# A change to a kernel

A Trainium2 kernel in raw Bass. Each change is traced through the code before it is run; then its result is given, and at the end why.

## The inputs

From the reference program:

~~~python
D_MODEL = 1024
BATCH = 1
SEQ = 2048
DEPTH = 1
CTX_LEN = 256
GRID_W = 64
MIX_W = D_MODEL
HEAD_DIM = 64
ATT_W = MIX_W // 2
HYENA_W = MIX_W - ATT_W
N_HEADS = ATT_W // HEAD_DIM
N_KV_HEADS = 2
GQA_GROUP = N_HEADS // N_KV_HEADS
KV_W = N_KV_HEADS * HEAD_DIM
ATT_SCALE = HEAD_DIM ** -0.5
WINDOW = 128
Q_BLOCK = 128
NEG_INF = -1e30
ROPE_THETA = 10000.0
ROPE_PAIRS = HEAD_DIM // 4
HYENA_ORDER = 2
HYENA_PROJ_W = (HYENA_ORDER + 1) * HYENA_W
HYENA_BANDS = 16
HYENA_EMB = 2 * HYENA_BANDS + 1
HYENA_FILTER_HIDDEN = 64
SHORT_CONV = 3
DECAY_TARGET = 1e-2
FAST_DECAY_PCT = 0.3
SLOW_DECAY_PCT = 1.5
K_OFF = ATT_W
V_OFF = ATT_W + KV_W
HY_OFF = ATT_W + 2 * KV_W
PROJ_W = HY_OFF + HYENA_PROJ_W
N_GROUPS = 4
EXPERTS_PER_GROUP = 8
N_EXPERTS = N_GROUPS * EXPERTS_PER_GROUP
EXPERT_HIDDEN = D_MODEL // 2
TOP_K = 2
MOE_BLOCK = 128
EPS = 1e-6
kernel_name = 'hymba_swa_hyena_hmoe_dit_block'
~~~

The reference program's inputs, by name, type and shape:

~~~text
x: float32 [1, 2048, 1024]
c: float32 [1, 1024]
ctx: float32 [1, 256, 1024]
c_ctx: float32 [1024]
ada_w: float32 [1, 1024, 6144]
ada_b: float32 [1, 6144]
norm1_w: float32 [1, 1024]
w_in: float32 [1, 1024, 2304]
q_norm_w: float32 [1, 64]
k_norm_w: float32 [1, 64]
attn_sink: float32 [1, 8]
hy_conv_w: float32 [1, 3, 1536]
hy_conv_b: float32 [1, 1536]
hy_w1: float32 [1, 33, 64]
hy_b1: float32 [1, 64]
hy_w2: float32 [1, 64, 64]
hy_b2: float32 [1, 64]
hy_w3: float32 [1, 64, 2048]
hy_sin_freq: float32 [1, 2, 64]
hy_skip: float32 [1, 2, 512]
group_norm_w: float32 [1, 1024]
w_out: float32 [1, 1024, 1024]
norm2_w: float32 [1, 1024]
router_g_w: float32 [1, 1024, 4]
router_g_b: float32 [1, 4]
router_e_w: float32 [1, 1024, 32]
router_e_b: float32 [1, 32]
exp_w1: float32 [1, 32, 1024, 512]
exp_w3: float32 [1, 32, 1024, 512]
exp_w2: float32 [1, 32, 512, 1024]
~~~

## The kernel

This version passes the check below. Parts that the changes do not touch are left out, as marked.

~~~python
from contextlib import ExitStack, contextmanager
import numpy as np
import concourse.bass as bass
from concourse import mybir
F32 = mybir.dt.float32
F32R = mybir.dt.float32r
I32 = mybir.dt.int32
U32 = mybir.dt.uint32
ALU = mybir.AluOpType
ACT = mybir.ActivationFunctionType
AX = mybir.AxisListType
P = 128
D = 1024
T = 2048
C = 256
KT = D // P
NT = T // P
# ... lines 18 to 21 left out
Q = 16
NE = 32
NG, EPG = 4, 8
FH = 512
# ... lines 26 to 28 left out
LANE = 128
NL = HW // LANE
NOWHERE = 4095
CAP = T
LOT = 32
# ... lines 34 to 132 left out
class Env:
    def __init__(self, nc, stack, inputs, debug=False):
        self.nc, self.stack, self.i, self.debug = nc, stack, inputs, debug
        self.sems = {}
    def sem(self, name):
        assert name not in self.sems
        self.sems[name] = self.nc.alloc_semaphore(name=name)
        return self.sems[name]
    def stage(self, clear):
        @contextmanager
        def scope():
            with ExitStack() as st:
                yield st
            if clear:
                self.nc.clear_and_free_semaphores(list(self.sems.values()))
                self.nc.all_engine_barrier(sem_only=True)
                self.sems = {}
        return scope()
    def sb(self, stack, name, shape, dt=F32):
        return stack.enter_context(self.nc.sbuf_tensor("sb_" + name, shape, dt))
    def ps(self, stack, name, shape, dt=F32):
        return stack.enter_context(self.nc.psum_tensor("ps_" + name, shape, dt))
# ... lines 155 to 157 left out
class Chain:
    def __init__(self, eng, sem):
        self.eng, self.sem, self.n = eng, sem, 0
# ... lines 161 to 164 left out
    def wait(self, n=None):
        self.eng.wait_ge(self.sem, self.n if n is None else n)
PW = 256
def stage12(e, g):
# ... lines 169 to 173 left out
    CHUNKS = T // 512
# ... lines 175 to 177 left out
    EX, EA = 8, 6
# ... lines 179 to 182 left out
    with e.stage(clear=False) as st:
# ... lines 184 to 249 left out
        scaled = e.sem("s1_rows_scaled")
# ... lines 251 to 287 left out
        block = st.enter_context(nc.Block(no_gpsimd_drain=True))
# ... lines 289 to 293 left out
        def _(sp):
# ... lines 295 to 300 left out
            def load_x(t):
                if t >= 2:
                    sp.wait_ge(scaled, t - 1)
# ... lines 304 to 358 left out
        def _(pe):
# ... lines 360 to 377 left out
            def turn(t):
                pe.wait_ge(scaled, t + 1)
                if t == 0:
                    pe.wait_ge(cols_ok, 2)
                else:
                    pe.wait_ge(x_a, t)
                    if t > EX:
                        pe.wait_ge(x_v, t - EX)
                for k in range(KT):
                    ins = pe.transpose(tp[:, k, :], xn[:, t % 2, k * P:(k + 1) * P], g.ident[:, :])
                ins.then_inc(x_t, 1)
# ... lines 389 to 456 left out
        def _(act):
# ... lines 458 to 485 left out
            def scale(t):
# ... lines 487 to 489 left out
                act.activation(xn[:, t % 2, :], xr[:, t % 2, :], ACT.Identity, scale=rs[:, t % 2, :]).then_inc(scaled, 1)
            def turned_copy(t):
                dst, at = x_tile(t)
                act.wait_ge(x_t, t + 1)
                first = 4 if t >= EX else 0
                act.copy(dst[:, first:KT, at:at + P], tp[:, first:KT, :]).then_inc(x_a, 1)
# ... lines 496 to 527 left out
            for s in range(N + 2):
# ... lines 529 to 551 left out
                if s == 30:
                    act.wait_ge(ld_win, 16)
                    act.wait_ge(scaled, NX)
# ... lines 555 to 564 left out
        def _(ve):
# ... lines 566 to 575 left out
            for first in range(0, 2 * CHUNKS, 2):
                pair, layer = (first, first + 1), first // CHUNKS
# ... lines 578 to 614 left out
            def scale(t):
# ... lines 616 to 618 left out
                ve.tensor_scalar(xn[:, t % 2, :], xr[:, t % 2, :], rs[:, t % 2, :], None, ALU.mult).then_inc(scaled, 1)
# ... lines 620 to 674 left out
        def _(pool):
# ... lines 676 to 686 left out
            def root(t):
                pool.wait_ge(summed, t + 1)
                if t >= 2:
                    pool.wait_ge(scaled, t - 1)
                pool.tensor_scalar(ss[:, t % 2, :], ss[:, t % 2, :], 1.0 / D, EPS, ALU.mult, ALU.add).then_inc(pol, 1)
# ... lines 692 to 700 left out
def stage3(e, g):
# ... lines 702 to 704 left out
    CH = T // 512
# ... lines 706 to 719 left out
    with e.stage(clear=False) as st:
# ... lines 721 to 730 left out
        table = g.fwd[:, :, :, :].rearrange("p q r k -> p (q r k)")
# ... lines 732 to 761 left out
        e.sems["last_spectra_stored"] = g.last_spectra
        block = st.enter_context(nc.Block(no_gpsimd_drain=True))
# ... lines 764 to 772 left out
        def _(sp):
# ... lines 774 to 810 left out
        def _(pe):
# ... lines 812 to 814 left out
            def product(job):
# ... lines 816 to 826 left out
                else:
                    _, high, low, _ = rows(n + 1)
# ... lines 829 to 835 left out
            def turn_values(job):
                kind, _, n = job
# ... lines 838 to 854 left out
            def turn(ct):
                pe.wait_ge(conv, ct + 1)
                for b in range(4):
                    if ct >= 1:
                        pe.wait_ge(z_cp, 4 * ct + b - 3)
                    for a in range(4):
                        ins = pe.transpose(ap[:, b, a * P:(a + 1) * P], y[:, 4 * b + a::Q], g.ident[:, :])
                    ins.then_inc(h_tr, 1)
# ... lines 863 to 879 left out
        def _(act):
            def weights_high(n):
                act.wait_ge(ldw[n % 2], 16 * ((n + 1) // 2))
                act.copy(wh[:, n % 2, :, :], w[:, n % 2, :, :]).then_inc(w_hi, 1)
            def modulate(n):
                x, _, _, a = rows(n)
# ... lines 886 to 889 left out
            def rows_high(n):
                x, high, _, _ = rows(n)
# ... lines 892 to 895 left out
            def weigh(n):
                kind, _, _ = qk[n]
# ... lines 898 to 957 left out
        def _(ve):
            ch = Chain(ve, dve)
            ve.memset(eps[:, :], EPS).then_inc(zeroed, 1)
            def modulate(n):
                x, _, _, a = rows(n)
# ... lines 963 to 966 left out
            def rows_low(n):
                x, high, low, _ = rows(n)
                ve.wait_ge(h_hi, n)
                ve.tensor_tensor(low, x, high.bitcast(F32), ALU.subtract).then_inc(lo, 1)
            def weights_low(n):
                ve.wait_ge(w_hi, n)
                ve.tensor_tensor(wl[:, n % 2, :, :], w[:, n % 2, :, :], wh[:, n % 2, :, :].bitcast(F32), ALU.subtract).then_inc(w_lo, 1)
            def rotate(n):
                kind, _, c = qk[n]
# ... lines 976 to 1031 left out
            for n in range(CH):
                first, last = max(n * 512 - 1, 0), T if n == CH - 1 else n * 512 + 511
# ... lines 1034 to 1044 left out
        def _(pool):
# ... lines 1046 to 1060 left out
def stage4(e, g):
# ... lines 1062 to 1080 left out
    with e.stage(clear=True) as st:
# ... lines 1082 to 1090 left out
        sp_ = e.sb(st, "sp", [P, 4, 32, 32])
# ... lines 1092 to 1113 left out
        e.sems["hyena_last_tile_stored"] = g.last_hyena_tile
        dve = e.sem("s4_dve")
        block = st.enter_context(nc.Block(no_gpsimd_drain=True))
# ... lines 1117 to 1122 left out
        def evacuated(eng, s, j, n):
            u = use_of[s, j, n]
            eng.wait_ge(r_act if uses[u] == "a" else r_dve, nth[u])
        @block.sync
        def _(sp):
# ... lines 1128 to 1183 left out
            sp.dma_start(g.wo[:, 0:KT // 2, :], i["w_out"][0, 0:D // 2].rearrange("(k p) n -> p k n", p=P)).then_inc(ld_att, 16)
# ... lines 1185 to 1190 left out
        def _(pe):
# ... lines 1192 to 1196 left out
            def first(j, n):
                l, o = jobs[j]
                if o == 0 and n == 0 and l >= 1:
                    pe.wait_ge(ld_z[l % 3], 16)
                if o == 1 and n % 2 == 0:
                    pe.wait_ge(z_ok, 4 * (j - 2) + n // 2 + 1)
                b = bank("I", j, n)
                for a in range(2):
                    ins = pe.matmul(rg[:, b, 256 * a:256 * a + 256], zr[l % 3][:, 2 * n + a, :],
                                    fwd[:, 2 * n + a, :, :].rearrange("p r k -> p (r k)"), start=True, stop=True)
                ins.then_inc(r_mm, 1)
# ... lines 1208 to 1336 left out
        def _(act):
# ... lines 1338 to 1343 left out
            def first(j, n):
                u = use_of["I", j, n]
                act.wait_ge(r_mm, u + 1)
                act.copy(sp_[:, :, 4 * n:4 * n + 4, :].rearrange("p s m g -> p m s g"),
                         rg[:, u % NB, :].rearrange("p (m s g) -> p m s g", m=4, s=4)).then_inc(r_act, 1)
# ... lines 1349 to 1387 left out
        def _(ve):
# ... lines 1389 to 1435 left out
        def _(pool):
# ... lines 1437 to 1451 left out
        self.half, self.par = half + off // 2, off % 2
# ... lines 1453 to 1455 left out
def wait(eng, sem, value):
    if not (isinstance(value, int) and value <= 0):
        eng.wait_ge(sem, value)
# ... lines 1459 to 1461 left out
def stage5(e, g):
    nc, i = e.nc, e.i
    KEYS = C + 3 * P
    with e.stage(clear=False) as st:
# ... lines 1466 to 1496 left out
        xr = [e.sb(st, f"xres{b}", [P, D]) for b in range(2)]
        x2 = [e.sb(st, f"x2_{b}", [P, D]) for b in range(2)]
        xn = [e.sb(st, f"xn2_{b}", [P, D]) for b in range(2)]
        h2T = e.sb(st, "h2T", [P, KT, P])
        lg = e.sb(st, "lg", [P, 2, NG + NE])
# ... lines 1502 to 1504 left out
        powers = e.sb(st, "powers", [P, 3])
        selg = e.sb(st, "selg", [P, NG, EPG])
# ... lines 1507 to 1515 stand in the diff
        M = e.ps(st, "M", [P, 2, 512])
        R = M[:, 1, 0:P]
# ... lines 1518 to 1525 left out
        e.sems["hyena_last_rows_gated_stored"] = g.last_gated
# ... lines 1527 to 1537 left out
        ex = e.sem("s5_exponentials")
# ... lines 1539 to 1542 left out
        pv = e.sem("s5_values_product")
# ... lines 1544 to 1567 left out
        sc = [e.sem(f"s5_records_scattered{b}") for b in range(2)]
        st_x = [e.sem(f"s5_rows_stored{b}") for b in range(2)]
        dve = e.sem("s5_dve")
        ps = e.sem("s5_pool")
        ld_h = [e.sem(f"s5_hyena_rows_loaded{b}") for b in range(2)]
        n2d = e.sem("s5_residual_variance_inverted")
        counted = e.sem("s5_rows_counted")
# ... lines 1575 to 1580 stand in the diff
        later = [
                  (upper[:, :], i["upper"]), (rank8[:, :], i["rank8"]), (slot0[:, :], i["slot0"]),
                  (token[:, :], i["token"]),
# ... lines 1584 to 1587 left out
                  (g1[:, :], g.gate_dram[0:D].partition_broadcast(P))]
        order = [4 * (p % 2) + p // 2 for p in range(NH)]
        turns = [(0, 1), (2,), (3,), (4,), (5, 6), (7,), (8,), (9,)]
        @block.sync
# ... lines 1592 to 1597 stand in the diff
                    row, quarters = gate_rows(g)
                    sp.dma_start(row, g.gate_dram[D:2 * D].partition_broadcast(P)).then_inc(ld_lead, 16)
                    for q in range(4):
                        sp.dma_start(quarters[q * (P // 4):(q + 1) * (P // 4), :],
                                     g.gate_dram[D + q * (D // 4):D + (q + 1) * (D // 4)].partition_broadcast(P // 4)).then_inc(ld_lead, 16)
# ... lines 1603 to 1610 left out
                if scores:
                    b = t.back(-1)
                    if b.n == 0:
                        sp.dma_start(wo[:, KT // 2:, :], i["w_out"][0, D // 2:].rearrange("(k p) n -> p k n", p=P)).then_inc(ld_wo, 16)
                        sp.wait_ge(g.last_gated, 16)
                if values:
                    wait(sp, res, t.n - 1)
                    sp.dma_start(xr[t.par][:, :], i["x"][0, bass.ds(t.n * P, P), :]).then_inc(ld_x[t.par], 16)
# ... lines 1619 to 1621 left out
                if route:
                    b = t.back(2)
                    sp.wait_ge(res, b.n + 1)
                    sp.dma_start(e.out[0, bass.ds(b.n * P, P), :], x2[b.par][:, :]).then_inc(st_x[b.par], 16)
                    sp.wait_ge(xnd, b.n + 1)
                    sp.dma_start(g.xn_dram[bass.ds(b.n * P, P), :], xn[b.par][:, :]).then_inc(st_x[b.par], 16)
                if t.n == 0:
                    queries()
                if scores:
                    b = t.back(-1)
                    wait(sp, t1, b.n - 1)
                    sp.dma_start(mix[b.par][:, 1, :], g.hyo_dram[bass.ds(b.n * P, P), :]).then_inc(ld_h[b.par], 16)
# ... lines 1634 to 1640 left out
            for b in range(2):
                sp.wait_ge(st_x[b], 32 * (NT // 2))
            sp.wait_ge(ld_lead, 16 * 10)
        @block.gpsimd
        def _(pool):
            carry = g.carry
            pool.memset(fill, NOWHERE).then_inc(setup, 1)
            pool.memset(carry[:, :], 0.0).then_inc(setup, 1)
# ... lines 1649 to 1651 left out
            pool.dma_start(g.table.rearrange("(p a) c -> p (a c)", p=P), fill).then_inc(filled, 16)
            pool.wait_ge(filled, 16)
            def do(ins):
                ins.then_inc(ps, 1)
                pool.wait_ge(ps, 1)
                pool.sem_clear(ps)
            def rsqrt(y, v, n):
                return pool.tensor_tensor(y, v, powers[:, 1:1 + n], ALU.pow)
            def step(t, scores, values, project, route, place):
                pl = t.back(3)
                b = pl.par
                def picks():
                    wait(pool, sc[b], 32 * pl.half)
# ... lines 1665 to 1667 left out
                    pool.wait_ge(rt1, pl.n + 1)
# ... lines 1669 to 1686 left out
                if place:
                    def weights():
                        pool.wait_ge(gex, pl.n + 1)
# ... lines 1690 to 1693 left out
                        do(pool.tensor_tensor(rec[:, b, 1, 1:2].bitcast(F32), rec[:, b, 0, 1:2].bitcast(F32), r4[:, b, 5:6],
                                              ALU.mult))
                    if pl.n == NT - 1:
                        pool.wait_ge(pxr, pl.n + 1)
                        pool.sem_inc(passed_p, 1)
                        do(pool.tensor_tensor(carry[:, :], pxs[:, 1, :], carry[:, :], ALU.add))
# ... lines 1700 to 1704 left out
                    else:
                        weights()
                        pool.wait_ge(pxr, pl.n + 1)
# ... lines 1708 to 1713 stand in the diff
                        do(pool.tensor_tensor(pos[:, :, :], pick[:, b, 0:2, :],
                                              pxs[:, 0:1, :].broadcast_to([P, 2, NE]), ALU.mult))
                        n = NE
# ... lines 1717 to 1719 left out
                        pool.tensor_copy(idx[:, b, :], pos[:, :, 0:1].rearrange("p a b -> p (a b)")).then_inc(rec_ok, 1)
                        pool.wait_ge(rec_ok, pl.n + 1)
                        pool.sem_inc(passed_p, 1)
                    for k in range(2):
                        pool.indirect_dma_start(g.table[0:NE * CAP, :],
# ... lines 1725 to 1730 stand in the diff
                    do(pool.tensor_scalar(nw[:, 1, :], ms[:, t.par, :], 1.0 / HW, EPS, ALU.mult, ALU.add))
                    rsqrt(nw[:, 0, :], nw[:, 1, :], 2).then_inc(mxr, 1)
            pipeline(pool, step)
            for b in range(2):
                pool.wait_ge(sc[b], 32 * (NT // 2 - b))
        @block.tensor
        def _(pe):
            pe.wait_ge(setup, 6)
            def step(t, scores, values, project, route, place):
                nx, pj, ro, pl = t.back(-1), t.back(1), t.back(2), t.back(3)
# ... lines 1741 to 1776 left out
                def tile_values(half, chunks=range(5)):
# ... lines 1778 to 1787 left out
                    if a == 4:
                        ins.then_inc(pv, 1)
# ... lines 1790 to 1803 left out
                def prefix():
                    pe.wait_ge(picked, pl.n + 1)
# ... lines 1806 to 1826 left out
                if t.n == NT:
# ... lines 1828 to 1834 left out
                    pe.wait_ge(pxr, pl.n + 1)
# ... lines 1836 to 1838 left out
                if t.n > NT:
# ... lines 1840 to 1842 left out
                    if route:
                        pe.wait_ge(pxr, pl.n + 1)
# ... lines 1845 to 1853 left out
                if place:
                    pe.wait_ge(pxr, pl.n + 1)
# ... lines 1856 to 1888 left out
        def _(act):
            def step(t, scores, values, project, route, place):
                nx, pj, ro, pl = t.back(-1), t.back(1), t.back(2), t.back(3)
# ... lines 1892 to 1908 left out
                def weights_high(k):
                    if k == KT // 2:
                        act.wait_ge(ld_wo, 16)
                    act.activation(woh[:, k, :], wo[:, k, :], ACT.Identity, scale=g.cols[:, C_GN + k:C_GN + k + 1])\
                       .then_inc(wo_hi, 1)
# ... lines 1914 to 1919 left out
                def square_rows():
                    act.wait_ge(res, ro.n + 1)
                    wait(act, sqa, min(ro.n + 2, NT) if isinstance(ro.n, int) else ro.n + 2)
                    wait(act, xnd, ro.n)
                    act.activation(xn[ro.par][:, :], x2[ro.par][:, :], ACT.Square, accum_out=n2[:, 3:4]).then_inc(sq2, 1)
                def weigh_groups():
                    act.wait_ge(picked, pl.n + 1)
                    act.activation(gexp[:, pl.par, :], lg[:, pl.par, 0:NG], ACT.Exp, bias=r4[:, pl.par, 0:1],
                                   accum_out=r4[:, pl.par, 4:5])
                    act.activation(r4[:, pl.par, 5:6], r4[:, pl.par, 3:4], ACT.Exp).then_inc(gex, 1)
# ... lines 1930 to 1970 left out
                if values:
                    act.wait_ge(pv, 2 * t.n + 2)
# ... lines 1973 to 1989 left out
        def _(ve):
# ... lines 1991 to 1993 left out
            def do(ins):
                ins.then_inc(dve, 1)
                ve.wait_ge(dve, 1)
                ve.sem_clear(dve)
            def step(t, scores, values, project, route, place):
                nx, pj, ro, pl = t.back(-1), t.back(1), t.back(2), t.back(3)
# ... lines 2000 to 2051 left out
                def read_prefix():
                    ve.wait_ge(px, pl.n + 1)
                    wait(ve, rec_ok, pl.n)
                    if pl.n == NT - 1:
                        ve.wait_ge(based, 1)
                        ve.sem_inc(passed, 1)
                        ve.tensor_copy(pxs[:, 1, :], Rt[:, 96:96 + NE]).then_inc(pxr, 1)
# ... lines 2059 to 2061 left out
                        ve.tensor_copy(idx[:, pl.par, :], selg[:, 0, 0:2]).then_inc(placed, 1)
                    else:
                        ve.tensor_copy(pxs[:, :, :], Rt[:, 64:64 + 2 * NE].rearrange("p (a b) -> p a b", a=2)).then_inc(pxr, 1)
# ... lines 2065 to 2074 left out
                def read_logits():
                    ve.wait_ge(rt, ro.n + 1)
                    wait(ve, rec_ok, ro.n - 1)
                    ve.tensor_tensor(lg[:, ro.par, :], Rt[:, 0:NG + NE], rb[:, :], ALU.add).then_inc(lgd, 1)
# ... lines 2079 to 2083 left out
                def first_half():
                    ve.wait_ge(ld_x[pj.par], 16 * (pj.half + 1))
                    wait(ve, st_x[pj.par], 32 * pj.half)
# ... lines 2087 to 2177 left out
def stage6(e, g):
    nc, i = e.nc, e.i
    FT = FH // P
    PARTS = 4
    GR = P // LOT
    FQ = 2 * FH // GR
    DQ = D // GR
    MANY = 1 + (T - P) // LOT
    TILES = NE + 2 * T // LOT
    SLOTS = TILES + MANY + 4
    SPLIT = 2
    with e.stage(clear=True) as st:
        raw13 = [g.lead[:, 0:2 * KT * FH].rearrange("p (m k f) -> p m k f", m=2, k=KT), g.raw13_1]
        w2 = g.w2
        e.sb(st, "raw13_room", [P, 2, KT, FH])
        for b in range(2):
# ... lines 2194 to 2199 stand in the diff
        info = g.info
        rec = e.sb(st, "brec", [P, SLOTS, 2], I32)
        quarter = e.sb(st, "quarter", [P, 1])
# ... lines 2203 to 2209 stand in the diff
        sg = e.sb(st, "sg", [P, FH])
        gT = e.sb(st, "gT", [P, FT - SPLIT, P])
        gTh = e.sb(st, "gTh", [P, SPLIT, P], F32R)
        gTl = e.sb(st, "gTl", [P, SPLIT, P], F32R)
        y = e.sb(st, "by", [P, D])
        lh = e.sb(st, "lot_hidden", [P, FQ])
        ls = e.sb(st, "lot_silu", [P, 2, 2 * LOT])
        lg = e.sb(st, "lot_gated", [P, 2, 2 * LOT])
# ... lines 2218 to 2229 left out
        rl = e.sem("s6_records_loaded")
        gat = e.sem("s6_rows_gathered")
        scat_l = e.sem("s6_lot_rows_added")
        scat_m = e.sem("s6_main_rows_added")
        tt = e.sem("s6_rows_turned")
        xf_v = e.sem("s6_turned_scaled_v")
        xf_a = e.sem("s6_turned_scaled_a")
# ... lines 2237 to 2246 left out
        y_ok = e.sem("s6_output_ready")
# ... lines 2248 to 2250 left out
        lsd = e.sem("s6_lot_silu")
        lgd = e.sem("s6_lot_gated")
        lym = e.sem("s6_lot_output_product")
# ... lines 2254 to 2260 stand in the diff
        passed = e.sem("s6_waits_passed")
        passed_s = e.sem("s6_waits_passed_by_sync")
        passed_t = e.sem("s6_waits_passed_by_tensor")
        passed_a = e.sem("s6_waits_passed_by_scalar")
        passed_v = e.sem("s6_waits_passed_by_vector")
        out_rows, xn_rows = e.out[0], g.xn_dram
        xn_quarters = g.xn_dram.rearrange("t (a d) -> (t a) d", a=GR)
        out_quarters = e.out[0].rearrange("t (a d) -> (t a) d", a=GR)
        block = st.enter_context(nc.Block(no_gpsimd_drain=True))
        def span(eng, ex):
            many = eng.value_load(info[0:1, 0, bass.ds(ex, 1)], min_val=1, max_val=MANY)
# ... lines 2272 to 2284 stand in the diff
            one(NE - 1, 1, NE // 2 - 1, True)
            return eng.value_load(info[0:1, 2, NE - 1:NE], min_val=0, max_val=TILES - NE) + NE
        def flat(t):
            return t.rearrange("p k f -> p (k f)")
        def piece(t, part):
            return flat(t)[:, part * (KT * FH // PARTS):(part + 1) * (KT * FH // PARTS)]
        def split2(t, f):
            return piece(t[0], PARTS - SPLIT + f)
        def gate(n):
            return rec[:, bass.ds(n, 1), 1:2].rearrange("p a b -> p (a b)").bitcast(F32)
        def load13(eng, ex, par, m):
            src = i[("exp_w1", "exp_w3")[m]][0, bass.ds(ex, 1)].rearrange("a (k p) f -> p (a k) f", p=P)
            eng.dma_start(raw13[par][:, m, :, :], src).then_inc(ldw13[m][par], 16)
        def load2(eng, ex, par):
            src = i["exp_w2"][0, bass.ds(ex, 1)].rearrange("a (k p) f -> p (a k) f", p=P)
            eng.dma_start(w2[par][:, :, :], src).then_inc(ldw2[par], 16)
# ... lines 2301 to 2307 stand in the diff
                    ve.wait_ge(hi[m], ex * PARTS + part + 1)
                    ve.tensor_tensor(piece(low[m], part), piece(raw13[par][:, m], part), piece(high[m], part).bitcast(F32),
                                     ALU.subtract).then_inc(lo[m], 1)
            def scaled(n):
                ve.wait_ge(tt, n + 1)
                for k in range(4):
                    ins = ve.tensor_scalar(xf[:, k, :], tpp[:, 0, k, :], g.scale2[:, k:k + 1],
                                           g.mods[:, 0, 24 + k:25 + k], ALU.mult, ALU.add)
                ins.then_inc(xf_v, 1)
            def rows_low(n):
                for h in range(2):
                    ks = slice(4 * h, 4 * h + 4)
                    ve.wait_ge(xhi[h], n + 1)
                    ve.tensor_tensor(flat(xl[:, ks, :]), flat(xf[:, ks, :]), flat(xh[:, ks, :]).bitcast(F32), ALU.subtract)\
                      .then_inc(xok[h], 1)
            def lot(n, x, ex, par, half, before):
                ve.wait_ge(lsd, x + 1)
                ve.sem_inc(passed_v, 1)
                ve.tensor_tensor(lg[:, :, :], ls[:, :, :], gp[:, 0, 0:FQ].rearrange("p (c t) -> p c t", c=2)[:, :, 2 * LOT:],
                                 ALU.mult).then_inc(lgd, 1)
                scaled(n + 1)
                rows_low(n + 1)
                ve.wait_ge(lym, x + 1)
                ve.wait_ge(scat_l, 16 * x + 16)
                ve.sem_inc(passed_v, 1)
                ve.scalar_tensor_tensor(out=ly[:, :], in0=yp[:, 0, 0:DQ], scalar=gate(n), in1=g2q[:, :],
                                        op0=ALU.mult, op1=ALU.mult).then_inc(y_ok, 1)
            def main(n, ex, par, half, last, lots):
                for f in range(SPLIT):
                    ve.wait_ge(hi2, SPLIT * ex + f + 1)
                    ve.tensor_tensor(split2(low, f), w2[par][:, f, :], split2(high, f).bitcast(F32), ALU.subtract).then_inc(lo2, 1)
                if not last:
                    weights_low(ex + 1, 1 - par, 0, (0,))
                ve.wait_ge(sgd, ex + 1)
                ve.wait_ge(hm[1], ex + 1)
                for c in range(FT):
                    cs = slice(c * P, (c + 1) * P)
                    ve.tensor_tensor(sg[:, cs], sg[:, cs], hp[:, 1, cs], ALU.mult).then_inc(gd, 1)
                for c in range(SPLIT):
                    ve.wait_ge(gtc, 4 * ex + c + 1)
                    ve.tensor_tensor(gTl[:, c, :], gp[:, c % 2, 0:P], gTh[:, c, :].bitcast(F32), ALU.subtract).then_inc(gtl, 1)
                scaled(n + 1)
                if not last:
                    weights_low(ex + 1, 1 - par, 1, (0,))
                rows_low(n + 1)
                if not last:
                    weights_low(ex + 1, 1 - par, 0, range(1, PARTS))
                ve.wait_ge(scat_m, 16 * ex + 16)
                for part in range(2):
                    cs = slice(part * 512, (part + 1) * 512)
                    ve.wait_ge(ym, 2 * ex + part + 1)
                    ins = ve.scalar_tensor_tensor(out=y[:, cs], in0=yp[:, part, :], scalar=gate(n), in1=g2[:, cs],
                                                  op0=ALU.mult, op1=ALU.mult)
# ... lines 2361 to 2370 stand in the diff
            def weights_high(ex, par, half, m, parts):
                act.wait_ge(ldw13[m][par], 16 * (half + 1))
                for part in parts:
                    act.copy(piece(high[m], part), piece(raw13[par][:, m], part)).then_inc(hi[m], 1)
            def scaled(n):
                act.wait_ge(tt, n + 1)
                for k in range(4, KT):
                    ins = act.activation(xf[:, k, :], tpp[:, 1, k - 4, :], ACT.Identity,
                                         bias=g.mods[:, 0, 24 + k:25 + k], scale=g.scale2[:, k:k + 1])
                ins.then_inc(xf_a, 1)
# ... lines 2381 to 2385 left out
            def lot(n, x, ex, par, half, before):
                act.activation(spark[:, :], g.ident[0:1, 0:1], ACT.Silu)
                act.wait_ge(lhm, x + 2)
                act.sem_inc(passed_a, 1)
                act.copy(lh[:, :], hp[:, 0, 0:FQ]).then_inc(lhc, 1)
                act.wait_ge(ltt, x + 1)
                act.sem_inc(passed_a, 1)
                act.activation(ls[:, :, :], gp[:, 0, 0:FQ].rearrange("p (c t) -> p c t", c=2)[:, :, 0:2 * LOT], ACT.Silu)\
                   .then_inc(lsd, 1)
                scaled(n + 1)
                rows_high(n + 1)
            def main(n, ex, par, half, last, lots):
                def gated_copied(c):
                    act.wait_ge(gtt, 4 * ex + c + 1)
                    dst = gTh[:, c, :] if c < SPLIT else gT[:, c - SPLIT, :]
                    act.copy(dst, gp[:, c % 2, 0:P]).then_inc(gtc, 1)
                act.wait_ge(hm[0], ex + 1)
                act.activation(sg[:, :], hp[:, 0, :], ACT.Silu).then_inc(sgd, 1)
                act.wait_ge(ldw2[par], 16 * (half + 1))
                for f in range(SPLIT):
                    act.copy(split2(high, f), w2[par][:, f, :]).then_inc(hi2, 1)
                if not last:
                    weights_high(ex + 1, 1 - par, half + par, 0, range(PARTS - SPLIT))
                act.wait_ge(hm[1], ex + 1)
                if not last:
                    weights_high(ex + 1, 1 - par, half + par, 1, (0,))
                gated_copied(0)
                gated_copied(1)
                scaled(n + 1)
                gated_copied(2)
                gated_copied(3)
                rows_high(n + 1)
                if not last:
                    for f in range(SPLIT):
# ... lines 2420 to 2446 stand in the diff
            def lot(n, x, ex, par, half, before):
                gather(n + 2)
                pool.wait_ge(y_ok, n + 2)
                pool.sem_inc(passed, 1)
                pool.tensor_copy(rows_lot[:, :], rows(n)).then_inc(picked_lot, 1)
                pool.wait_ge(picked_lot, 2 * x + 1)
                pool.sem_inc(passed, 1)
                pool.tensor_scalar(rows_lot[:, :], rows_lot[:, :], float(GR), quarter[:, 0:1], ALU.mult, ALU.add).then_inc(picked_lot, 1)
                pool.wait_ge(picked_lot, 2 * x + 2)
                pool.wait_ge(scat_m, 16 * ex + 16)
                pool.wait_ge(scat_l, 16 * before + 16)
                pool.sem_inc(passed, 1)
                pool.indirect_dma_start(out_quarters, bass.IndirectOffsetOnAxis(ap=rows_lot[:, :], axis=0), ly[:, :], None,
                                        bounds_check=GR * T - 1, oob_is_err=False, compute_op=ALU.add).then_inc(scat_l, 16)
            def main(n, ex, par, half, last, lots):
                gather(n + 2)
                pool.wait_ge(y_ok, n + 2)
                pool.sem_inc(passed, 1)
                pool.tensor_copy(rows_out[:, :], rows(n)).then_inc(picked_out, 1)
                pool.wait_ge(picked_out, ex + 1)
                pool.wait_ge(scat_m, 16 * ex + 16)
                pool.wait_ge(scat_l, 16 * lots + 16)
# ... lines 2469 to 2485 stand in the diff
            for b in range(2):
                for m in range(2):
                    sp.sem_inc(ldw13[m][b], 16)
            sp.sem_inc(ldw2[0], 16)
            def records(ex, many, lots):
                with sp.If(many > 1):
                    with sp.Fori(0, many - 1) as b:
                        sp.wait_ge(rl, 16 * (lots + ex + b + 1))
                        lot = g.table[bass.ds(ex * CAP + P + b * LOT, LOT), :].unsqueeze(0).broadcast_to([GR, LOT, 2])
                        sp.dma_start(rec[:, bass.ds(lots + ex + b, 1), :].rearrange("p a b -> p (a b)"), lot).then_inc(rl, 16)
# ... lines 2496 to 2512 stand in the diff
                sp.sem_inc(passed_s, 1)
                for m in range(2):
                    sp.wait_ge(lo[m], PARTS * (ex + 1))
# ... lines 2516 to 2524 stand in the diff
            for k in range(2):
                sp.wait_ge(rl, 16 * (total + k + 1))
                sp.dma_start(rec[:, bass.ds(total + k, 1), :], g.table[NE * CAP:NE * CAP + P, :].unsqueeze(1)).then_inc(rl, 16)
        @block.tensor
# ... lines 2529 to 2535 stand in the diff
            def lot(n, x, ex, par, half, before):
                pe.wait_ge(xf_v, n + 1)
# ... lines 2538 to 2541 left out
                for k in range(KT):
                    for q in range(GR):
                        m, c = 2 * q // GR, 2 * q % GR // 2
                        ins = pe.matmul(hp[q * LOT:(q + 1) * LOT, 0, 0:FQ], xf[:, k, 0:LOT],
                                        raw13[par][:, m, k, c * FQ:(c + 1) * FQ], start=(k == 0), stop=(k == KT - 1),
                                        tile_position=(0, q * LOT), skip_group_check=True)
# ... lines 2548 to 2550 left out
                turn(n + 1, range(KT), True).then_inc(tt, 1)
# ... lines 2552 to 2557 left out
                pe.wait_ge(y_ok, n + 1)
# ... lines 2559 to 2565 left out
            def main(n, ex, par, half, last, lots):
                def hidden(m):
                    for k in range(KT):
                        if k % (KT // PARTS) == 0:
                            pe.wait_ge(lo[m], ex * PARTS + k // (KT // PARTS) + 1)
# ... lines 2571 to 2601 left out
                turn(n + 1, range(4), True)
                turn_gated(0)
                turn(n + 1, range(4, KT), False).then_inc(tt, 1)
                turn_gated(1)
                pe.wait_ge(ldw2[par], 16 * (half + 1))
                pe.wait_ge(y_ok, n + 1)
                pe.sem_inc(passed_t, 1)
                output_split(0)
                turn_gated(2)
                pe.wait_ge(gtl, SPLIT * ex + 2)
                turn_gated(3)
# ... lines 2613 to 2619 stand in the diff
def program(nc, inputs, out, debug=False):
    with ExitStack() as stack:
        e = Env(nc, stack, inputs, debug)
        e.out = out
        g = Shared()
        g.cols = e.sb(stack, "cols", [P, P])
        g.mods = e.sb(stack, "mods", [P, 2, 48])
        g.scale1 = e.sb(stack, "scale1", [P, 2, KT])
        g.scale2 = e.sb(stack, "scale2", [P, KT])
        g.ident = e.sb(stack, "ident", [P, P])
        g.filt_dram = e.dram("filt", [2, NL, Q, 2, P, LANE])
        g.gate_dram = e.dram("gate", [2 * D])
        g.hy_dram = e.dram("hy_in", [3, T, HW])
        mid = stack.enter_context(ExitStack())
        with nc.sbuf_tensor("sb_hTl", [P, KT, T], F32R, side="right") as g.hTl:
            pass
        g.hT = mid.enter_context(nc.sbuf_tensor("sb_hT", [P, KT, T], F32, side="right"))
        with nc.sbuf_tensor("sb_hcTl", [P, KT, C], F32R, side="right") as g.hcTl:
# ... lines 2638 to 2643 stand in the diff
            pass
        with nc.sbuf_tensor("sb_table_room", [P, Q, 2, P], F32):
            with nc.sbuf_tensor("sb_win", [P, 2, KT, PW], F32) as g.win:
                pass
            with nc.sbuf_tensor("sb_winl", [P, 2, KT, PW], F32R) as g.winl:
                with nc.sbuf_tensor("sb_winh", [P, 2, KT, PW], F32R) as g.winh:
                    pass
# ... lines 2651 to 2655 left out
        with ExitStack() as room:
            e.sb(room, "lead_room", [P, 10240])
            with nc.sbuf_tensor("sb_raw_wo", [P, KT, D], F32) as g.wo:
                pass
            for name in ("wol_room", "woh_room"):
                e.sb(room, name, [P, KT, D])
# ... lines 2662 to 2664 left out
        tables = stack.enter_context(ExitStack())
        g.fwd = e.sb(tables, "fwd4", [P, Q, 2, P])
        with nc.sbuf_tensor("sb_gate_room0", [P, Q, LANE], F32):
            with nc.sbuf_tensor("sb_zr0", [P, Q, LANE], F32) as g.zr0:
                with nc.sbuf_tensor("sb_gate_room1", [P, Q, LANE], F32):
                    with nc.sbuf_tensor("sb_yh", [P, 32, LANE], F32) as g.yh:
                        pass
        g.last_gated = nc.alloc_semaphore(name="hyena_last_rows_gated_stored")
        g.last_hyena_tile = nc.alloc_semaphore(name="hyena_last_tile_stored")
# ... lines 2674 to 2679 stand in the diff
        stage4(e, g)
        tables.close()
        g.lead = e.sb(stack, "lead", [P, 10240])
        with nc.sbuf_tensor("sb_raw13_1", [P, 2, KT, FH], F32) as g.raw13_1:
            with nc.sbuf_tensor("sb_w2_0", [P, FH // P, D], F32) as w2_0:
                with nc.sbuf_tensor("sb_w2_1", [P, FH // P, D], F32) as w2_1:
                    pass
# ... lines 2687 to 2692 stand in the diff
        stage5(e, g)
        att.close()
        stage6(e, g)
# ... lines 2696 to 2712 left out
~~~

## The check

Each version is built for the chip and then run in the instruction-level simulator with its race detector on. The run must end, and the outputs must be finite and agree with the reference within bounds. A version can fail by a data race, a semaphore race, a deadlock, NaN or inf, wrong values, a read of memory that it has not written, or a refusal by the build. The simulator fills memory that was never written with NaN and refuses most reads of bytes that still belong to an earlier tile.

## Change 1, to the kernel above

~~~diff
--- before.py
+++ after.py
@@ -1507,9 +1507,11 @@
         pick = e.sb(st, "pick", [P, 2, 3, NE])
         pos = e.sb(st, "pos", [P, 2, NE])
         pxs = e.sb(st, "pxs", [P, 2, NE])
-        idx = e.sb(st, "idx", [P, 2, 2], I32)
-        rec = e.sb(st, "rec", [P, 2, 2, 2], I32)
+        idx, rec = g.slots, g.records
         base = e.sb(st, "slot_base", [P, NE])
+        first_rec = e.sb(st, "first_records", [P, 2], I32)
+        first_row = e.sb(st, "first_row_numbers", [P, 1], I32)
+        EARLY = NT - 3
         S = e.ps(st, "S", [P, 3 * 512])
         PT = e.ps(st, "PT", [P, 2, 512])
         OT = e.ps(st, "OT", [P, 2, 2, P])
@@ -1575,6 +1577,9 @@
         based = e.sem("s5_last_base_ready")
         placed = e.sem("s5_last_slots_ready")
         ld_lead = e.sem("s5_first_expert_loaded")
+        ld_first = e.sem("s5_first_records_loaded")
+        blanked = e.sem("s5_first_rows_cleared")
+        numbered = e.sem("s5_first_row_numbers_ready")
         passed = e.sem("s5_waits_passed_v")
         passed_p = e.sem("s5_waits_passed_p")
         block = st.enter_context(nc.Block(no_gpsimd_drain=True))
@@ -1592,6 +1597,9 @@
         def _(sp):
             def step(t, scores, values, project, route, place):
                 if t.n == NT:
+                    for b in range(2):
+                        sp.wait_ge(sc[b], 32 * ((EARLY + 1 - b) // 2))
+                    sp.dma_start(first_rec[:, :], g.table[0:P, :]).then_inc(ld_first, 16)
                     sp.wait_ge(pv, 2 * NT)
                     for m, name in enumerate(("exp_w1", "exp_w3")):
                         sp.dma_start(first_weights(g, m), i[name][0, 0].rearrange("(k p) f -> p k f", p=P)).then_inc(ld_lead, 16)
@@ -1708,6 +1716,8 @@
                         pool.sem_inc(passed_p, 1)
                         do(pool.tensor_tensor(pxs[:, 0, :], pxs[:, 0, :], carry[:, :], ALU.add))
                         do(pool.tensor_tensor(carry[:, :], pxs[:, 1, :], carry[:, :], ALU.add))
+                        if pl.n == EARLY - 1:
+                            do(pool.tensor_scalar(carry[:, 0:1], carry[:, 0:1], float(P), None, ALU.max))
                         if pl.n == NT - 2:
                             pool.tensor_tensor(base[:, :], carry[:, :], slot0[:, :], ALU.add).then_inc(based, 1)
                         do(pool.tensor_tensor(pxs[:, 0, :], pxs[:, 0, :], slot0[:, :], ALU.add))
@@ -1725,6 +1735,17 @@
                                                 bass.IndirectOffsetOnAxis(ap=idx[:, b, k:k + 1], axis=0),
                                                 rec[:, b, k, :], None, bounds_check=NE * CAP - 1,
                                                 oob_is_err=True).then_inc(sc[b] if pl.n < NT - 1 else g.last_records, 16)
+                if t.n == NT:
+                    pool.wait_ge(pv, 2 * NT)
+                    pool.memset(g.xg[:, :], 0.0).then_inc(blanked, 1)
+                    pool.wait_ge(ld_first, 16)
+                    pool.tensor_copy(first_row[:, :], first_rec[:, 0:1]).then_inc(numbered, 1)
+                    pool.wait_ge(blanked, 1)
+                    pool.wait_ge(numbered, 1)
+                    for b in range(2):
+                        pool.wait_ge(st_x[b], 32 * ((EARLY + 1 - b) // 2))
+                    pool.indirect_dma_start(g.xg[:, :], None, g.xn_dram[0:EARLY * P, :], bass.IndirectOffsetOnAxis(ap=first_row[:, :], axis=0),
+                                            bounds_check=EARLY * P - 1, oob_is_err=False).then_inc(g.first_rows, 16)
                 if values:
                     pool.wait_ge(sqa, t.n + 1)
                     pool.sem_inc(passed_p, 1)
@@ -2194,6 +2215,7 @@
             e.sb(st, f"w2_room{b}", [P, FT, D])
         e.sems["last_records_scattered"] = g.last_records
         e.sems["second_expert_w2_loaded"] = g.second_w2
+        e.sems["first_rows_gathered"] = g.first_rows
         high = [e.sb(st, f"w{1 + 2 * m}h", [P, KT, FH], F32R) for m in range(2)]
         low = [e.sb(st, f"w{1 + 2 * m}l", [P, KT, FH], F32R) for m in range(2)]
         g2, g2q = gate_rows(g)
@@ -2203,7 +2225,8 @@
         rows_in = e.sb(st, "rows_in", [P, 1], I32)
         rows_out = e.sb(st, "rows_out", [P, 1], I32)
         rows_lot = e.sb(st, "rows_lot", [P, 1], I32)
-        xg = e.sb(st, "xg", [P, D])
+        xg = g.xg
+        st.enter_context(nc.sbuf_tensor("sb_xg_room", [P, D], F32, side="right"))
         xf = e.sb(st, "bxf", [P, KT, P])
         xh = e.sb(st, "bxh", [P, KT, P], F32R)
         xl = e.sb(st, "bxl", [P, KT, P], F32R)
@@ -2254,7 +2277,6 @@
         picked_in = e.sem("s6_rows_in_picked")
         picked_out = e.sem("s6_rows_out_picked")
         picked_lot = e.sem("s6_lot_rows_out_picked")
-        clean = e.sem("s6_buffers_cleared")
         blank = e.sem("s6_records_cleared")
         nowhere = e.sem("s6_no_rows_named")
         quartered = e.sem("s6_quarters_numbered")
@@ -2272,13 +2294,21 @@
             lots = eng.value_load(info[0:1, 1, bass.ds(ex, 1)], min_val=0, max_val=TILES - NE)
             return many, lots
         def experts(eng, lot, main):
+            def first():
+                many, _ = span(eng, 0)
+                main(0, 0, 0, 0, False, 0)
+                with eng.If(many > 1):
+                    with eng.Fori(0, many - 1) as b:
+                        lot(b + 1, b, 0, 0, 0, 0)
             def one(ex, par, half, last):
                 many, lots = span(eng, ex)
                 with eng.If(many > 1):
                     with eng.Fori(0, many - 1) as b:
                         lot(lots + ex + b, lots + b, ex, par, half, lots)
                 main(lots + ex + many - 1, ex, par, half, last, lots + many - 1)
-            with eng.Fori(0, NE // 2 - 1) as pair:
+            first()
+            one(1, 1, 0, False)
+            with eng.Fori(1, NE // 2 - 1) as pair:
                 one(2 * pair, 0, pair, False)
                 one(2 * pair + 1, 1, pair, False)
             one(NE - 2, 0, NE // 2 - 1, False)
@@ -2301,7 +2331,6 @@
         @block.vector
         def _(ve):
             ve.memset(rec[:, :, :], NOWHERE).then_inc(blank, 1)
-            ve.memset(xg[:, :], 0.0).then_inc(clean, 1)
             ve.sem_inc(y_ok, 1)
             def weights_low(ex, par, m, parts):
                 for part in parts:
@@ -2361,10 +2390,12 @@
                 ins.then_inc(y_ok, 1)
                 if not last:
                     weights_low(ex + 1, 1 - par, 1, range(1, PARTS))
-            weights_low(0, 0, 0, range(PARTS))
+            weights_low(0, 0, 0, (0,))
+            scaled(0)
+            weights_low(0, 0, 0, (1,))
+            rows_low(0)
+            weights_low(0, 0, 0, range(2, PARTS))
             weights_low(0, 0, 1, range(PARTS))
-            scaled(0)
-            rows_low(0)
             experts(ve, lot, main)
         @block.scalar
         def _(act):
@@ -2420,27 +2451,26 @@
                         act.wait_ge(ysp, SPLIT * ex + f + 1)
                         weights_high(ex + 1, 1 - par, half + par, 0, (PARTS - SPLIT + f,))
                     weights_high(ex + 1, 1 - par, half + par, 1, range(1, PARTS))
-            for m in range(2):
-                weights_high(0, 0, 0, m, range(PARTS))
+            weights_high(0, 0, 0, 0, (0, 1))
             scaled(0)
             rows_high(0)
+            weights_high(0, 0, 0, 0, range(2, PARTS))
+            weights_high(0, 0, 0, 1, range(PARTS))
             experts(act, lot, main)
         @block.gpsimd
         def _(pool):
             for q in range(GR):
                 pool.memset(quarter[q * LOT:(q + 1) * LOT, :], q).then_inc(quartered, 1)
             pool.wait_ge(quartered, GR)
-            pool.wait_ge(clean, 1)
             pool.memset(rows_lot[:, :], NOWHERE).then_inc(nowhere, 1)
             def rows(n):
                 return rec[:, bass.ds(n, 1), 0:1].rearrange("p a b -> p (a b)")
             def gather(n):
                 pool.wait_ge(rl, 16 * (n + 2))
-                if not (isinstance(n, int) and n == 0):
-                    pool.wait_ge(tt, n)
+                pool.wait_ge(tt, n)
                 pool.sem_inc(passed, 1)
                 pool.tensor_copy(rows_in[:, :], rows(n)).then_inc(picked_in, 1)
-                pool.wait_ge(picked_in, n + 1)
+                pool.wait_ge(picked_in, n)
                 pool.sem_inc(passed, 1)
                 pool.indirect_dma_start(xg[:, :], None, xn_rows, bass.IndirectOffsetOnAxis(ap=rows_in[:, :], axis=0),
                                         bounds_check=T - 1, oob_is_err=False).then_inc(gat, 16)
@@ -2469,17 +2499,16 @@
                 pool.sem_inc(passed, 1)
                 pool.indirect_dma_start(out_rows, bass.IndirectOffsetOnAxis(ap=rows_out[:, :], axis=0), y[:, :], None,
                                         bounds_check=T - 1, oob_is_err=False, compute_op=ALU.add).then_inc(scat_m, 16)
-            gather(0)
-            gather(1)
             pool.wait_ge(nowhere, 1)
             pool.indirect_dma_start(y[:, :], None, xn_rows, bass.IndirectOffsetOnAxis(ap=rows_lot[:, :], axis=0),
                                     bounds_check=T - 1, oob_is_err=False).then_inc(scat_m, 16)
             pool.indirect_dma_start(ly[:, :], None, xn_quarters, bass.IndirectOffsetOnAxis(ap=rows_lot[:, :], axis=0),
                                     bounds_check=GR * T - 1, oob_is_err=False).then_inc(scat_l, 16)
+            gather(1)
             total = experts(pool, lot, main)
             pool.wait_ge(scat_m, 16 * NE + 16)
             pool.wait_ge(scat_l, 16 * (total - NE) + 16)
-            pool.wait_ge(gat, 16 * (total + 2))
+            pool.wait_ge(gat, 16 * (total + 1))
             pool.sem_inc(passed, 1)
         @block.sync
         def _(sp):
@@ -2496,17 +2525,25 @@
                 sp.wait_ge(rl, 16 * (lots + ex + many))
                 sp.dma_start(rec[:, bass.ds(lots + ex + many - 1, 1), :], g.table[bass.ds(ex * CAP, P), :].unsqueeze(1))\
                   .then_inc(rl, 16)
+            def first_records(many, lots):
+                sp.wait_ge(rl, 16)
+                sp.dma_start(rec[:, 0:1, :], g.table[0:P, :].unsqueeze(1)).then_inc(rl, 16)
+                with sp.If(many > 1):
+                    with sp.Fori(0, many - 1) as b:
+                        sp.wait_ge(rl, 16 * (b + 2))
+                        lot = g.table[bass.ds(P + b * LOT, LOT), :].unsqueeze(0).broadcast_to([GR, LOT, 2])
+                        sp.dma_start(rec[:, bass.ds(b + 1, 1), :].rearrange("p a b -> p (a b)"), lot).then_inc(rl, 16)
             first, second = span(sp, 0), span(sp, 1)
             sp.wait_ge(blank, 1)
             sp.wait_ge(g.last_records, 32)
             sp.sem_inc(passed_s, 1)
             sp.sem_inc(rl, 16)
             sp.sem_inc(lhm, 1)
-            records(0, *first)
+            first_records(*first)
             records(1, *second)
             sp.wait_ge(g.second_w2, 16)
             sp.sem_inc(ldw2[1], 16)
-            def next_weights(ex, par):
+            def next_weights(ex, par, lots_last=False):
                 records(ex + 2, *span(sp, ex + 2))
                 many, lots = span(sp, ex)
                 sp.wait_ge(lhm, lots + many)
@@ -2516,9 +2553,13 @@
                     sp.sem_inc(passed_s, 1)
                     load13(sp, ex + 2, par, m)
                 sp.wait_ge(ym, 2 * ex + 2)
+                if lots_last:
+                    sp.wait_ge(y_ok, many + 1)
                 sp.sem_inc(passed_s, 1)
                 load2(sp, ex + 2, par)
-            with sp.Fori(0, NE // 2 - 1) as pair:
+            next_weights(0, 0, True)
+            next_weights(1, 1)
+            with sp.Fori(1, NE // 2 - 1) as pair:
                 next_weights(2 * pair, 0)
                 next_weights(2 * pair + 1, 1)
             total = sp.value_load(info[0:1, 2, NE - 1:NE], min_val=0, max_val=TILES - NE) + NE
@@ -2529,7 +2570,7 @@
         def _(pe):
             def turn(n, ks, first):
                 if first:
-                    pe.wait_ge(gat, 16 * (n + 1))
+                    pe.wait_ge(gat, 16 * n)
                 for k in ks:
                     ins = pe.transpose(tpp[:, k // 4, k % 4, :], xg[:, k * P:(k + 1) * P], g.ident[:, :])
                 return ins
@@ -2613,7 +2654,8 @@
                 output_split(1)
                 for f in range(SPLIT, FT):
                     output(f)
-            turn(0, range(KT), True).then_inc(tt, 1)
+            pe.wait_ge(g.first_rows, 16)
+            turn(0, range(KT), False).then_inc(tt, 1)
             experts(pe, lot, main)
 class Shared:
     pass
@@ -2638,6 +2680,8 @@
             pass
         g.hcT = mid.enter_context(nc.sbuf_tensor("sb_hcT", [P, KT, C], F32, side="right"))
         g.carry = e.sb(stack, "carry", [P, NE])
+        g.slots = e.sb(stack, "idx", [P, 2, 2], I32)
+        g.records = e.sb(stack, "rec", [P, 2, 2, 2], I32)
         g.first_piece = 2
         g.last_spectra = nc.alloc_semaphore(name="last_spectra_stored")
         with nc.sbuf_tensor("sb_hcTh", [P, KT, C], F32R) as g.hcTh:
@@ -2674,6 +2718,8 @@
         stage3(e, g)
         mid.close()
         att = stack.enter_context(ExitStack())
+        with nc.sbuf_tensor("sb_xg", [P, D], F32, side="right") as g.xg:
+            pass
         g.kT = att.enter_context(nc.sbuf_tensor("sb_kT", [2 * HD, NKV, T + 2 * P], F32, side="right"))
         g.v = att.enter_context(nc.sbuf_tensor("sb_v", [P, NT + 4, NKV * HD], F32, side="right"))
         g.hyo_dram = e.dram("hy_out", [T, HW])
@@ -2687,6 +2733,7 @@
         g.w2 = [w2_0, w2_1]
         g.second_w2 = nc.alloc_semaphore(name="second_expert_w2_loaded")
         g.last_records = nc.alloc_semaphore(name="last_records_scattered")
+        g.first_rows = nc.alloc_semaphore(name="first_rows_gathered")
         g.info = g.lead[:, 2 * KT * FH + D + D // 4:2 * KT * FH + D + D // 4 + 3 * NE].bitcast(I32).rearrange("p (a n) -> p a n", a=3)
         g.xn_dram = e.dram("xn", [T, D])
         g.table = e.dram("table", [NE * CAP + P, 2], I32)
~~~

### Trace

1. Hunks in order.
 - Stage 5 buffers: `idx`/`rec` become `g.slots`/`g.records`; `first_rec`, `first_row` and `EARLY = NT - 3` = 13 are new.
 - New semaphores `ld_first`, `blanked`, `numbered`.
 - sync at `t.n == NT` waits on `sc` and loads `g.table[0:P]`.
 - pool clamps `carry[:, 0:1]` to at least 128 at tile 12.
 - pool at t=16 clears `g.xg` and gathers into it from `xn_dram[0:1664]`, raising `g.first_rows`.
 - Stage 6: `xg = g.xg` with a right-side room, `clean` removed.
 - `experts`: expert 0 runs main first, then its lots; loops start at pair 1.
 - vector and scalar prologues reordered.
 - `gather` starts at 1, with counts lowered by one.
 - `first_records`, `lots_last`, `turn(0)` on `first_rows`.
 - `program`: new handles and semaphore.

2. Does the clamp run where the count is an integer? Place for tile 12 is at t=15. There `scores` (tile t+1=16) is off, so this step differs from the steady ones. The pipeline helper is left out, but `scores` is used as a Python flag, so t=15 cannot share a body with t=14. Order at tile 12: `pxs += carry`, `carry += pxs[1]`, then max with 128. Tiles 13 to 15 therefore place expert 0 at slot 128 or later. `base`, formed at tile 14, and the final `carry` inherit it. Slots 0..127 hold only early tokens or the fill value 4095.

3. Counts of the sync waits. `32 * ((13+1-b)//2)` gives 224 for b=0 (tiles 0,2..12, seven) and 192 for b=1 (six). Can tile 14's scatter meet 224 early? `wait(pool, sc[b], 32 * pl.half)` makes tile 14 wait for 224 itself, and tile 13 for 192. Tile 15 uses `g.last_records`. No ambiguity.

4. Can sync at t=16 block what it waits for? Tile 12 is placed by pool in t=15, needing sync's work of t≤15 only. Pool at t=16 waits `pv` 32 (tensor's t=15), `ld_first` (sync's t=16, itself waiting on t=15) and `st_x`. Tile 12's rows are stored at t=14. No cycle appears in the printed lines.

5. `st_x` waits are also 224 and 192. Tile 14's stores follow `res >= 15`, which follows `wait(ve, st_x[pj.par], 32 * pj.half)` = 224; tile 13's follow 192. The gather source ends at row 1664, while later stores write rows from 1664 up. Disjoint.

6. Is the table load racing with tile 13's scatter? Both are in flight at t=16. The scatter names `g.table[0:NE * CAP, :]` as destination, but its rows are slots ≥128 for expert 0 or ≥2048 for others, so no byte of rows 0..127 is written. The two scatters k=0 and k=1 of each tile have no wait between them, so a detector charging a scatter with its whole view would already object to them in the passing version. A read-against-scatter rule could still differ; a residual risk remains.

7. `g.xg` memory. It is allocated on the right, freed, then `g.kT` takes the same right edge: kT is 2*2304*4 = 18432 bytes, xg 4096, so xg lies inside kT. Last kT readers are tensor's score matmuls, before the values products. Matmuls complete in program order, per the Trainium skill's TensorE page, so `pool.wait_ge(pv, 2 * NT)` closes it. In stage 6, after `att.close()`, `sb_xg_room` reserves the same right edge.

8. Pool to pool: the skill's GPSIMD page warns that consecutive Pool instructions are no barrier between its cores. `blanked` and `numbered` are waited before the gather. `first_row` is int32, and the fill 4095 exceeds 1663 and is skipped, leaving zeros. Every byte of xg is written.

9. `first_row` belongs to stage 5 and the gather may outlive it. What can stage 6 write there before `first_rows`? Scalar writes only high[0] parts 0 and 1, vector only `brec` and low[0] part 0, pool `quarter` and `rows_lot`; everything else on scalar and vector follows `scaled(0)`, hence `tt`, hence `first_rows`. The address sum needs left-out allocations, so an overlap with low[0] part 0 cannot be excluded by sum. `idx`/`rec`, whose scatter is tied to `last_records` and not `first_rows`, were moved to permanent room, which closes that one.

10. Gather counts. gather(1): `rl >= 48` is the initial 16 plus slots 0 and 1; `tt >= 1` follows turn(0); `picked_in >= 1`. Bodies n=0..total-1 call gather(n+2), ending at total+1, so `gat` ends at 16*(total+1). `turn(n)` waits 16n. All agree.

11. Slots. `first_records`: slot 0 after rl 16, slot b+1 after 16*(b+2). records(1) starts at slot many0, waiting 16*(many0+1). With many0=2: slots 0, 1, then 2. The main slot 0 and lots from row P match `lot(b + 1, b, ...)`.

12. Expert 0's lots after main 0: are weights and banks safe? Lots read `raw13[0]` and `w2[0]`. Reload of raw13[0] waits `lhm >= many` (1 + many-1), and w2[0] waits `y_ok >= many + 1` (1 initial, 1 main, many-1 lots). Main 0 prepares expert 1 from par 1. PSUM: tensor waits `y_ok >= 2` before yp at n=1. hp readers finish before `gd`, and gp readers before `gtc`/`gtl`; `gtl` is printed as waited, and turn_gated and output bodies are left out but need those values.

13. Is the lot's scatter ordered after main 0's? Lot with ex=0 waits `scat_m >= 16`, met by the blank gather; main 0's accumulate may still fly. One expert's slots name different tokens, so rows differ and no read-modify-write meets another. Main 1 waits `scat_m` 32 and `scat_l` 16*(many0-1)+16. Same precision question as step 6, and expert 0 likely has a lot because of the clamp.

14. Deadlock in stage 6: the last lot of expert 0 calls gather(many0+1). Its record is expert 1's or expert 2's, and `records(ex + 2)` precedes sync's new waits. The prologue pair: scalar gives hi 1, 2, then xhi; vector needs hi 1, tt, hi 2, xhi, hi 3. It runs. Loop ranges cover experts 2..29, then 30 and 31.

15. Weighing. No certain fault was found. Riskiest new access: the write of `g.xg` over kT, closed by `pool.wait_ge(pv, 2 * NT)`. Next come the unordered but row-disjoint scatters of steps 6 and 13, a race only if the detector is coarse, and the address of `first_row`. The forecast is a pass, with a data race as the main alternative.

Verdict before the run: it passes the check (chance of passing: 70 in 100).

### Result

The version passed the check. It also gave the right result on a Trainium2 chip.

## Why change 1 passed

A near version failed with a data race:

~~~text
RaceCondition: Single-core race (core 0)
WRITE(sb_bxh) without proper synchronization with prior op READ(sb_idx) that updates last_records_scattered to 16, but this WRITE only waited on last_records_scattered >= 0 since its last clear or decrement (32 increments before that are not counted).
Prior Instruction I-10635 :  PL DMACopy out=[dt.int32@scr_table_set:[[2, 65536], [1, 2]]] in=[dt.int32@sb_rec_set+4:[[8, 128], [1, 2]], dt.int32@sb_idx_set+2:[[4, 128], [1, 1]], R[Pool_val_65535_10633]] queue=qPoolDynamic mode=Copy oob_is_err=True cce_op=AluOpType.bypass single_packet=False ant_dge_precooked=False  update:S[last_records_scattered]+=16
[cut]
~~~

From that version to this one:

~~~diff
--- before.py
+++ after.py
@@ -1508,6 +1508,5 @@
         pos = e.sb(st, "pos", [P, 2, NE])
         pxs = e.sb(st, "pxs", [P, 2, NE])
-        idx = e.sb(st, "idx", [P, 2, 2], I32)
-        rec = e.sb(st, "rec", [P, 2, 2, 2], I32)
+        idx, rec = g.slots, g.records
         base = e.sb(st, "slot_base", [P, NE])
         first_rec = e.sb(st, "first_records", [P, 2], I32)
@@ -2682,4 +2681,6 @@
         g.hcT = mid.enter_context(nc.sbuf_tensor("sb_hcT", [P, KT, C], F32, side="right"))
         g.carry = e.sb(stack, "carry", [P, NE])
+        g.slots = e.sb(stack, "idx", [P, 2, 2], I32)
+        g.records = e.sb(stack, "rec", [P, 2, 2, 2], I32)
         g.first_piece = 2
         g.last_spectra = nc.alloc_semaphore(name="last_spectra_stored")
~~~

The change starts expert 0 before the last records are scattered. In the new stage 6 the first transposes wait only for `g.first_rows`, so scalar and vector reach `scaled(0)`, `rows_high(0)` and `rows_low(0)` with no wait on `g.last_records`; only sync waits `g.last_records, 32`. The last tile's scatters still read `idx` and `rec` then.

The line that keeps this right is `idx, rec = g.slots, g.records`, with `g.slots` and `g.records` allocated on the program's `stack`, so stage 6 never reuses those bytes.

The near version kept both as stage 5 tensors. Its message shows the result: WRITE(`sb_bxh`) against READ(`sb_idx`) by Pool DMACopy I-10635, which raises `last_records_scattered` to 16, with the write having waited only for 0. `sb_bxh` is `xh`, written, to judge by its name and the `xhi` wait in `rows_low`, by scalar in `rows_high`, whose body is left out; the scatter into `scr_table_set` is the indirect DMA of tile 15. The rule, from the message, is that a compute write over index bytes that an earlier indirect DMA reads must be ordered after that DMA's semaphore.

Before the change, `gather(0)` waited on `rl`, which sync raises only after `g.last_records`, so the first transposes, and `xh` behind them, were ordered after the scatter. `first_row` needed no such move: every write behind the transposes is ordered after its gather, which raises `first_rows`, and the pass shows that no earlier write of stage 6 raced with it.

The trace in hindsight. Step 9 decided it: it names the `idx`/`rec` scatter as tied to `last_records` and not `first_rows`, and the permanent room as what closes it. Step 15 instead ranks the write of `g.xg` over kT as riskiest; the near run failed on `idx`.

Step 9's list of early writes is incomplete: before `gather(1)` waits on `tt`, pool also issues the DMAs into `y` and `ly`. The index 4095 is skipped for `y`, whose bound is 2047, but it lies within `GR * T - 1` = 8191, so `ly` is written with no wait on `first_rows`. Step 13 has a false count: main 1 is passed `lots + many - 1`, so its `scat_l` wait also counts expert 1's own lots; `16*(many0-1)+16` is what expert 1's lots wait for, and main 1 only where it has no lots. Neither fault changes the verdict. The counts 224, 192, 18432 and 4096 recompute correctly.

The pass settles, for the simulator, the doubts of steps 6 and 13 about row-disjoint scatters and of step 9 about `first_row`'s address. Steps 2, 9 and 12 leaned on left-out lines.

To carry over. When a change lets a later stage begin before an earlier stage's last DMA has finished, list every SBUF operand that DMA reads, offsets included, and check that its bytes are either kept out of reuse or that each new writer is ordered after that DMA's reads, as by its own semaphore.
